# Final layer norm: statistics of alternate row tiles moved to the Scalar engine, with separate centred buffers for those tiles

A Trainium2 kernel in raw Bass, reviewed for correctness before it was run.

## The reference

~~~python
import jax, jax.numpy as jnp
from jax import lax
import numpy as np
D_MODEL = 1024
BATCH = 1
SEQ = 1024
DEPTH = 1
ML_WIDTH = D_MODEL // 2
ML_HEADS = 4
ML_HEAD_DIM = ML_WIDTH // ML_HEADS
ML_CHUNK = 128
G_WIDTH = D_MODEL // 4
G_HEADS = 4
G_HEAD_DIM = G_WIDTH // G_HEADS
G_CHUNK = 128
C_WIDTH = D_MODEL // 4
C_GROUPS = 4
CONV_WIDTH = 31
MIX_WIDTH = ML_WIDTH + G_WIDTH + C_WIDTH
P_IN = 4 * ML_WIDTH + 2 * ML_HEADS + 2 * G_WIDTH + 2 * C_WIDTH
N_EXPERTS = 16
N_GROUPS = 4
EXPERTS_PER_GROUP = N_EXPERTS // N_GROUPS
TOP_K = 2
D_EXPERT = D_MODEL // 2
DEEPNORM_ALPHA = (2.0 * DEPTH) ** 0.25
DEEPNORM_BETA = (8.0 * DEPTH) ** -0.25
LN_EPS = 1e-5
kernel_name = "hybrid_mlstm_gmlp_conv_groupmoe_deepnorm"
def layer_norm(x, w, b, eps=LN_EPS):
    xf = x.astype(jnp.float32)
    mu = xf.mean(-1, keepdims=True)
    var = jnp.square(xf - mu).mean(-1, keepdims=True)
    return ((xf - mu) * lax.rsqrt(var + eps) * w.astype(jnp.float32) + b.astype(jnp.float32)).astype(x.dtype)
def mlstm_chunkwise(q, k, v, i_pre, f_pre):
    B_, S_, H_, Dh = q.shape
    L = ML_CHUNK
    NC = S_ // L
    f32 = jnp.float32
    def chunks(t):
        return t.astype(f32).reshape(B_, NC, L, H_, -1).transpose(0, 3, 1, 2, 4)
    q_c = chunks(q)
    k_c = chunks(k) * (Dh ** -0.5)
    v_c = chunks(v)
    logi = i_pre.astype(f32).reshape(B_, NC, L, H_).transpose(0, 3, 1, 2)
    logf = jax.nn.log_sigmoid(f_pre.astype(f32)).reshape(B_, NC, L, H_).transpose(0, 3, 1, 2)
    b = jnp.cumsum(logf, axis=-1)
    g = b[..., -1]
    a = g[..., None] - b + logi
    def step(carry, xs):
        C, n, m = carry
        k_j, v_j, a_j, g_j = xs
        m_new = jnp.maximum(g_j + m, a_j.max(-1))
        w = jnp.exp(a_j - m_new[..., None])
        decay = jnp.exp(g_j + m - m_new)
        C_new = decay[..., None, None] * C + jnp.einsum('bhl,bhld,bhle->bhde', w, k_j, v_j)
        n_new = decay[..., None] * n + jnp.einsum('bhl,bhld->bhd', w, k_j)
        return (C_new, n_new, m_new), (C, n, m)
    init = (jnp.zeros((B_, H_, Dh, Dh), f32), jnp.zeros((B_, H_, Dh), f32), jnp.zeros((B_, H_), f32))
    xs = (jnp.moveaxis(k_c, 2, 0), jnp.moveaxis(v_c, 2, 0), jnp.moveaxis(a, 2, 0), jnp.moveaxis(g, 2, 0))
    _, (C_prev, n_prev, m_prev) = lax.scan(step, init, xs)
    C_prev = jnp.moveaxis(C_prev, 0, 2)
    n_prev = jnp.moveaxis(n_prev, 0, 2)
    m_prev = jnp.moveaxis(m_prev, 0, 2)
    causal = jnp.tril(jnp.ones((L, L), bool))
    log_d = jnp.where(causal, b[..., :, None] - b[..., None, :] + logi[..., None, :], -jnp.inf)
    log_inter = b + m_prev[..., None]
    m_row = jnp.maximum(log_inter, log_d.max(-1))
    p = jnp.einsum('bhcld,bhcsd->bhcls', q_c, k_c) * jnp.exp(log_d - m_row[..., None])
    w_inter = jnp.exp(log_inter - m_row)
    num = jnp.einsum('bhcls,bhcsd->bhcld', p, v_c) + w_inter[..., None] * jnp.einsum('bhcld,bhcde->bhcle', q_c, C_prev)
    den = p.sum(-1) + w_inter * jnp.einsum('bhcld,bhcd->bhcl', q_c, n_prev)
    h = num / jnp.maximum(jnp.abs(den), jnp.exp(-m_row))[..., None]
    return h.transpose(0, 2, 3, 1, 4).reshape(B_, S_, H_ * Dh)
def mixer(x, w_in, b_in, mlstm_norm_w, gmlp_norm_w, gmlp_norm_b, gmlp_ws, gmlp_bs,
          conv_w, conv_b, conv_norm_w, conv_norm_b, w_out):
    B_, S_, _ = x.shape
    proj = x @ w_in + b_in
    sizes = (ML_WIDTH,) * 4 + (ML_HEADS,) * 2 + (G_WIDTH,) * 2 + (C_WIDTH,) * 2
    q, k, v, o, i_pre, f_pre, gu, gv, ca, cb = jnp.split(proj, np.cumsum(sizes)[:-1].tolist(), axis=-1)
    heads = lambda t: t.reshape(B_, S_, ML_HEADS, ML_HEAD_DIM)
    h = mlstm_chunkwise(heads(q), heads(k), heads(v), i_pre, f_pre)
    hh = h.reshape(B_, S_, ML_HEADS, ML_HEAD_DIM)
    mu = hh.mean(-1, keepdims=True)
    var = jnp.square(hh - mu).mean(-1, keepdims=True)
    hh = ((hh - mu) * lax.rsqrt(var + 1e-6)).reshape(B_, S_, ML_WIDTH) * mlstm_norm_w.astype(jnp.float32)
    h_a = (jax.nn.sigmoid(o.astype(jnp.float32)) * hh).astype(x.dtype)
    u = jax.nn.gelu(gu)
    z = layer_norm(jax.nn.gelu(gv), gmlp_norm_w, gmlp_norm_b)
    z = z.reshape(B_, S_ // G_CHUNK, G_CHUNK, G_HEADS, G_HEAD_DIM)
    ws = gmlp_ws * jnp.tril(jnp.ones((G_CHUNK, G_CHUNK), gmlp_ws.dtype))
    z = jnp.einsum('hts,bcshd->bcthd', ws, z) + gmlp_bs.T[:, :, None]
    h_b = u * z.reshape(B_, S_, G_WIDTH)
    c = ca * jax.nn.sigmoid(cb)
    c = lax.conv_general_dilated(c, conv_w[:, None, :], window_strides=(1,),
                                 padding=[(CONV_WIDTH - 1, 0)],
                                 dimension_numbers=('NWC', 'WIO', 'NWC'),
                                 feature_group_count=C_WIDTH) + conv_b
    h_c = jax.nn.silu(layer_norm(c, conv_norm_w, conv_norm_b))
    return jnp.concatenate([h_a, h_b, h_c], axis=-1) @ w_out
def moe(x, router_w, router_b, w_gate, w_up, w_down):
    B_, S_, D_ = x.shape
    xt = x.reshape(B_ * S_, D_)
    s = jax.nn.sigmoid(xt.astype(jnp.float32) @ router_w.astype(jnp.float32))
    sel = s + router_b.astype(jnp.float32)
    gscore = lax.top_k(sel.reshape(-1, N_GROUPS, EXPERTS_PER_GROUP), 2)[0].sum(-1)
    gidx = jnp.argmax(gscore, axis=-1)
    in_group = (jnp.arange(N_EXPERTS) // EXPERTS_PER_GROUP)[None, :] == gidx[:, None]
    _, eidx = lax.top_k(jnp.where(in_group, sel, -jnp.inf), TOP_K)
    gate = jnp.take_along_axis(s, eidx, axis=1)
    gate = gate / gate.sum(-1, keepdims=True)
    combine = (jax.nn.one_hot(eidx, N_EXPERTS, dtype=jnp.float32) * gate[..., None]).sum(1).astype(x.dtype)
    out = jnp.zeros_like(xt)
    for e in range(N_EXPERTS):
        hid = jax.nn.silu(xt @ w_gate[e]) * (xt @ w_up[e])
        out = out + combine[:, e:e + 1] * (hid @ w_down[e])
    return out.reshape(B_, S_, D_)
def setup_inputs(seed: int = 0) -> dict:
    key = jax.random.key(seed)
    ks = jax.random.split(key, 24)
    f32 = jnp.float32
    nrm = lambda k, shape, scale: jax.random.normal(k, shape, f32) * scale
    L = DEPTH
    x = nrm(ks[0], (BATCH, SEQ, D_MODEL), 1.0)
    v_lo = 2 * ML_WIDTH
    w_in = nrm(ks[1], (L, D_MODEL, P_IN), D_MODEL ** -0.5)
    w_in = w_in.at[:, :, v_lo:v_lo + ML_WIDTH].multiply(DEEPNORM_BETA)
    f_lo = 4 * ML_WIDTH + ML_HEADS
    b_in = nrm(ks[2], (L, P_IN), 0.02).at[:, f_lo:f_lo + ML_HEADS].add(jnp.linspace(3.0, 6.0, ML_HEADS))
    mlstm_norm_w = 1.0 + nrm(ks[3], (L, ML_WIDTH), 0.02)
    gmlp_norm_w = 1.0 + nrm(ks[4], (L, G_WIDTH), 0.02)
    gmlp_norm_b = nrm(ks[5], (L, G_WIDTH), 0.02)
    gmlp_ws = nrm(ks[6], (L, G_HEADS, G_CHUNK, G_CHUNK), G_CHUNK ** -0.5)
    gmlp_bs = 1.0 + nrm(ks[7], (L, G_HEADS, G_CHUNK), 0.02)
    conv_w = nrm(ks[8], (L, CONV_WIDTH, C_WIDTH), CONV_WIDTH ** -0.5)
    conv_b = nrm(ks[9], (L, C_WIDTH), 0.02)
    conv_norm_w = 1.0 + nrm(ks[10], (L, C_WIDTH), 0.02)
    conv_norm_b = nrm(ks[11], (L, C_WIDTH), 0.02)
    w_out = nrm(ks[12], (L, MIX_WIDTH, D_MODEL), MIX_WIDTH ** -0.5 * DEEPNORM_BETA)
    ln1_w = 1.0 + nrm(ks[13], (L, D_MODEL), 0.02)
    ln1_b = nrm(ks[14], (L, D_MODEL), 0.02)
    router_w = nrm(ks[15], (D_MODEL, N_EXPERTS), D_MODEL ** -0.5)
    router_b = nrm(ks[16], (N_EXPERTS,), 0.01)
    w_gate = nrm(ks[17], (L, N_EXPERTS, D_MODEL, D_EXPERT), D_MODEL ** -0.5)
    w_up = nrm(ks[18], (L, N_EXPERTS, D_MODEL, D_EXPERT), D_MODEL ** -0.5)
    w_down = nrm(ks[19], (L, N_EXPERTS, D_EXPERT, D_MODEL), D_EXPERT ** -0.5 * DEEPNORM_BETA)
    ln2_w = 1.0 + nrm(ks[20], (L, D_MODEL), 0.02)
    ln2_b = nrm(ks[21], (L, D_MODEL), 0.02)
    return {"x": x, "w_in": w_in, "b_in": b_in, "mlstm_norm_w": mlstm_norm_w,
            "gmlp_norm_w": gmlp_norm_w, "gmlp_norm_b": gmlp_norm_b, "gmlp_ws": gmlp_ws, "gmlp_bs": gmlp_bs,
            "conv_w": conv_w, "conv_b": conv_b, "conv_norm_w": conv_norm_w, "conv_norm_b": conv_norm_b,
            "w_out": w_out, "ln1_w": ln1_w, "ln1_b": ln1_b, "router_w": router_w, "router_b": router_b,
            "w_gate": w_gate, "w_up": w_up, "w_down": w_down, "ln2_w": ln2_w, "ln2_b": ln2_b}
def reference(x, w_in, b_in, mlstm_norm_w, gmlp_norm_w, gmlp_norm_b, gmlp_ws, gmlp_bs,
              conv_w, conv_b, conv_norm_w, conv_norm_b, w_out, ln1_w, ln1_b, router_w, router_b,
              w_gate, w_up, w_down, ln2_w, ln2_b):
    for l in range(DEPTH):
        y = mixer(x, w_in[l], b_in[l], mlstm_norm_w[l], gmlp_norm_w[l], gmlp_norm_b[l], gmlp_ws[l], gmlp_bs[l],
                  conv_w[l], conv_b[l], conv_norm_w[l], conv_norm_b[l], w_out[l])
        x = layer_norm(DEEPNORM_ALPHA * x + y, ln1_w[l], ln1_b[l])
        y = moe(x, router_w, router_b, w_gate[l], w_up[l], w_down[l])
        x = layer_norm(DEEPNORM_ALPHA * x + y, ln2_w[l], ln2_b[l])
    return x
_drawn_inputs = setup_inputs
def setup_inputs(seed=0):
    import zlib
    import numpy as np
    out = dict(_drawn_inputs(seed))
    spreads = {}
    factors = {'mlstm_norm_w': 4.084,
     'gmlp_norm_w': 8.0,
     'gmlp_norm_b': 5.277,
     'gmlp_bs': 8.0,
     'conv_b': 2.928,
     'conv_norm_w': 4.363,
     'conv_norm_b': 4.345,
     'ln2_w': 2.952,
     'ln2_b': 2.749}
    for name, (base, spread) in spreads.items():
        noise = np.random.default_rng([zlib.crc32(name.encode()), seed]).standard_normal(out[name].shape)
        drawn = base * np.exp(spread * noise) if base else spread * noise
        out[name] = __import__('jax').numpy.asarray(drawn.astype(out[name].dtype))
    for name, factor in factors.items():
        out[name] = (out[name] * factor).astype(out[name].dtype)
    return out
~~~

## The kernel before

This version passed the check below.

Parts that the change does not touch are left out, as marked.

~~~python
from contextlib import ExitStack
import concourse.bass as bass
import numpy as np
from concourse import mybir
F32 = mybir.dt.float32
F32R = mybir.dt.float32r
I32 = mybir.dt.int32
BF16 = mybir.dt.bfloat16
ALU = mybir.AluOpType
AF = mybir.ActivationFunctionType
AX = mybir.AxisListType
P = 128
D = 1024
SEQ = 1024
KC = D // P
T = SEQ // P
HEADS = 4
DH = 128
MLW = HEADS * DH
GW = 256
GHD = GW // HEADS
CW = 256
TAPS = 31
NE = 16
NG = 4
EG = NE // NG
DE = 512
FC = DE // P
ALPHA = 2.0 ** 0.25
LN_EPS = 1e-5
ML_EPS = 1e-6
KSCALE = DH ** -0.5
NEG = -1.0e30
TILES_MAX = (2 * SEQ + NE * (P - 1)) // P
SMALL = 1160
UNITS = 12
C_Q, C_K, C_V, C_O, C_GATE = 0, MLW, 2 * MLW, 3 * MLW, 4 * MLW
C_GU = C_GATE + 2 * HEADS
C_GV = C_GU + GW
C_CA = C_GV + GW
GROUPS = [(C_GATE, 2 * HEADS + GW), (C_GV, GW), (C_CA, 2 * CW), (C_Q, MLW), (C_K, MLW), (C_V, MLW), (C_O, MLW)]
JOBS = 8
DH2 = DE // 2
PASSES = ((0, 0), (1, 0), (0, 1))
PRIMED = 1
ADDED = 32
# ... lines 47 to 68 left out
class Links:
    def __init__(self, eng, sem, name):
# ... lines 71 to 73 left out
        self.base = 0
    def done(self, ins):
        self.n += 1
        ins.then_inc(self.sem, 1)
        return self.base + self.n
    def link(self, ins):
        self.eng.wait_ge(self.sem, self.done(ins))
    def settle(self):
        if self.n:
# ... lines 83 to 85 left out
def hybrid_kernel(nc, x, w_in, b_in, mlstm_norm_w, gmlp_norm_w, gmlp_norm_b, gmlp_ws, gmlp_bs,
# ... lines 87 to 89 left out
    with ctx:
        def sb(name, shape, dt=F32):
            return ctx.enter_context(nc.sbuf_tensor(name, shape, dt))
        def sem(name):
            return ctx.enter_context(nc.semaphore(name))
        def dram(name, shape, dt=F32):
            return nc.dram_tensor(name, shape, dt, kind="Internal").ap()
# ... lines 97 to 111 left out
        WR = sb("split_weights", [P, 24576], F32R)
        XR = sb("split_rows", [P, 2, KC, P], F32R)
        HR = sb("split_hidden", [P, 2, FC, P], F32R)
# ... lines 115 to 126 left out
        NF = 9130
# ... lines 128 to 156 left out
        NC_ = T * HEADS
# ... lines 158 to 218 left out
        C = at("b", HEADS, DH + 1)
# ... lines 220 to 261 left out
        psum = ctx.enter_context(nc.psum_tensor("banks", [P, 8, 512], F32))
# ... lines 263 to 277 left out
        SMALL_LOADS = len(small_loads)
# ... lines 279 to 286 left out
        ev_out = [sem(f"spill{i}_stored") for i in range(4)]
        dve_own, act_own = sem("dve_own"), sem("act_own")
        ws_ready, ws_read = sem("ws_transposed"), sem("ws_copied")
        gv_stats, gv_rstd, z_ready, z_mixed, hb_ready, hb_out = (
# ... lines 291 to 298 left out
        kq_in, v_in, nm_in, og_hb_in, x_in = (
            [sem(f"{n}_loaded{b}") for b in range(2)] for n in ("kq", "v", "negM", "gate_hb", "x"))
        fin_std = sem("ln2_deviation")
        y_summed, taps_done = sem("out_projection_summed"), sem("taps_done")
        ones_col = sem("value_ones_column")
        kT_ps, kT_sb, nm_masked, e_sb, st_ps, pt_sb, ii_ps, inter_sb, num_sb, vw_sb, state_ps, c_sb = (
            sem(n) for n in ("k_transposed", "kT_copied", "negM_masked", "decays_ready", "scores_ready",
                             "weighted_scores_ready", "numerators_ready", "inter_scaled", "numerators_summed",
                             "weighted_v_ready", "state_products_ready", "state_updated"))
        h_stats, h_std, ha_ready, hT_ps, xr_hi, xr_lo, y_half = (
            sem(n) for n in ("head_stats", "head_deviation", "ha_ready", "h_transposed", "h_hi", "h_lo", "out_projected"))
        r_stats, r_std, x1_ready, x1_out, x1T_ps, x1T_sb, lg_ps, lg_read = (
            sem(n) for n in ("ln1_stats", "ln1_deviation", "x1_ready", "x1_stored", "x1_transposed", "x1T_copied",
                             "logits_ready", "logits_read"))
        ln1_in = sem("ln1_rows_loaded")
        rt_exp, dispatch_ready, rank_ps, hot_ready, tok_ps, tok_ready = (
            sem(n) for n in ("router_exp", "dispatch_ready", "ranks_ready", "one_hots_ready", "tokens_summed", "tokens_ready"))
        xw_hi, xw_lo, xw_used = sem("expert_hi"), sem("expert_lo"), sem("expert_units_used")
        idx_ready, xe_in, xeT_ps, xe_hi, xe_lo = (
            sem(n) for n in ("tile_tokens_ready", "rows_gathered", "rows_transposed", "rows_hi", "rows_lo"))
        rows_filled = sem("unused_rows_filled")
        gate_hot_ready, gate_sums_ps, gates_ready, sum_index_ready, out_idx_ready, acc_done = (
            sem(n) for n in ("gate_one_hots_ready", "slot_gates_summed", "slot_gates_ready", "sum_index_ready",
                             "tile_sums_ready", "sums_complete"))
        gate_ps, up_ps, sil_sb, hid_sb, hidT_ps, hr_hi, hr_lo, y_ps, y_sb, y_out = (
            sem(n) for n in ("gate_ready", "up_ready", "silu_ready", "hidden_ready", "hidden_transposed", "hidden_hi",
                             "hidden_lo", "down_ready", "down_copied", "down_stored"))
        acc_in = [sem(f"sums_loaded{i}") for i in range(T)]
        fin_stats, bias_ready, fin_diag, fin_ps, out_ready, stored = (
            sem(n) for n in ("ln2_stats", "bias_parts_ready", "ln2_scales_ready", "result_summed", "result_ready", "stored"))
        block = ctx.enter_context(nc.Block())
        waits_passed = sem("waits_passed")
        def wait_apart(eng, signal, count):
            eng.wait_ge(signal, count)
            eng.sem_inc(waits_passed, 1)
        def staged_unit(n):
            return stage[:, staged_slot(n), :]
        def staged_slot(n):
            return 8 + n if n < 4 else n % 8
        def staged_count(n):
            return 16 * (1 if n < 4 else n // 8 + (1 if n % 8 < 4 else 2))
        up_bank, hidT_bank = (1, 7), (6, 0)
        WORD = T ** (NE // 2) - 1
        BEFORE = [staged_count(28 + (u - 4) % 8) // 16 for u in range(8)] + [1] * 4
        def unit_source(e, u):
            if u < 8:
                return (gate_v, up_v)[u // 4][bass.ds(e, 1), :, 2 * (u % 4):2 * (u % 4) + 2, :].rearrange("e p k n -> p (e k) n")
            a, f = divmod(u - 8, 2)
            return down_v[bass.ds(e, 1), :, a, f, :].rearrange("e p n -> p (e n)")
        def unit_slot(u):
            return stage[:, u, :].rearrange("p (k n) -> p k n", k=2) if u < 8 else stage[:, u, :]
        def unit_split(u, part):
            if u < 8:
                return (wg, wu)[u // 4][:, part, 2 * (u % 4):2 * (u % 4) + 2, :]
            return wd[:, part, u - 8, :]
        def wait_unit_used(eng, u, e, g):
            if u % 4 == 3:
                eng.wait_ge((gate_ps, up_ps, y_ps)[u // 4], (2 * g + 2) if u // 4 == 1 else (g + 1))
            else:
                eng.wait_ge(xw_used, e * 9 + (u // 4) * 3 + u % 4 + 1)
        def each_tile(eng, regs, body, own=None):
# ... lines 360 to 372 left out
            def expert(e, more):
# ... lines 374 to 376 left out
                with eng.If(extra > 0):
                    with eng.Fori(0, extra):
                        one(e, False, more)
                one(e, True, more)
            with eng.Fori(0, NE - 1) as i:
                expert(eng.snap(i, min_val=0, max_val=NE - 2), True)
            expert(NE - 1, False)
            if own:
                own.settle()
            return eng.snap(g_reg, min_val=NE, max_val=TILES_MAX)
        def load_unit(sp, e, u):
            sp.dma_start(unit_slot(u), unit_source(e, u)).then_inc(st_full[u], 16)
        def sp_experts(sp):
            sp.wait_ge(hT_ps, T)
            for u in range(8):
                load_unit(sp, 0, u)
            sp.wait_ge(lg_ps, PRIMED + T)
            sp.wait_ge(x1_out, PRIMED + 32 * T)
            for u in range(8, UNITS):
                load_unit(sp, 0, u)
            with sp.Fori(1, NE) as i:
                e = sp.snap(i, min_val=1, max_val=NE - 1)
                for u in range(UNITS):
                    sp.wait_ge(xw_lo, UNITS * (e - 1) + u + 1)
                    load_unit(sp, e, u)
            sp.wait_ge(xw_lo, UNITS * NE)
            sp.wait_ge(acc_done, 1)
            for t in range(T):
                sp.dma_start(final(t), acc_dram[P + t * P:P + (t + 1) * P, :]).then_inc(acc_in[t], 16)
            for t in range(T):
                sp.wait_ge(out_ready, t + 1)
                sp.dma_start(out_tiles[t], final(t)).then_inc(stored, 16)
            sp.wait_ge(stored, 16 * T)
        def final(t):
            return arena[:, t * D:(t + 1) * D]
        bias_rows = whole[0:3, 0:D]
        bias_part = [arena[0:3, 8192 + i * 512:8192 + (i + 1) * 512].bitcast(BF16) for i in range(3)]
        bias_rest = arena[0:3, 9728:9728 + D]
        bias_sum = arena[0:3, 9728 + D:9728 + 2 * D]
        scales = [sil[:, i * P:(i + 1) * P] for i in range(2)]
        def pool_experts(pool, own):
            def gather(j, first=False):
                if not first:
                    pool.wait_ge(xe_in, 16 * j)
                pool.tensor_copy(tok1, tok[:, bass.ds(j, 1)]).then_inc(idx_ready, 1)
                if not first:
                    pool.wait_ge(xeT_ps, j)
                if first:
                    pool.wait_ge(idx_ready, 1)
                else:
                    wait_apart(pool, idx_ready, j + 1)
                pool.indirect_dma_start(out=xe, out_offset=None, in_=x1_dram,
                                        in_offset=bass.IndirectOffsetOnAxis(ap=tok1, axis=0)).then_inc(xe_in, 16)
            def add_rows(g):
                pool.wait_ge(y_out, ADDED + 16 * g)
                pool.tensor_copy(tok_out, tok_sums[:, bass.ds(g, 1)]).then_inc(out_idx_ready, 1)
                pool.wait_ge(y_sb, PRIMED + g + 1)
                wait_apart(pool, out_idx_ready, g + 1)
                pool.indirect_dma_start(out=acc_dram, out_offset=bass.IndirectOffsetOnAxis(ap=tok_out, axis=0), in_=ys,
                                        in_offset=None, compute_op=ALU.add).then_inc(y_out, 16)
            def body(e, g, last, more):
# ... lines 438 to 442 left out
            pool.wait_ge(tok_ready, 1)
            gather(0, True)
            gather(1)
            for i, src in enumerate((ln2_w[0], ln2_b[0])):
                pool.dma_start(ln2[:, i, :], src.partition_broadcast(P)).then_inc(y_out, 16)
            pool.wait_ge(sum_index_ready, 1)
            total = each_tile(pool, "pool", body)
# ... lines 450 to 453 left out
        def pe_experts(pe):
            pe.wait_ge(dispatch_ready, 1)
            n = T * NE
            flat = disp.rearrange("p t e -> p (t e)")
            pe.matmul(bank(0)[:, 0:n], stri, flat, start=True, stop=False)
            for j in range(1, T):
                pe.matmul(bank(0)[:, j * NE:n], ones_bf, flat[:, 0:n - j * NE], start=False, stop=(j == T - 1))
            for t in range(T):
                last = pe.matmul(bank(1)[:, 0:NE], ones_bf, disp[:, t, :], start=(t == 0), stop=(t == T - 1))
# ... lines 463 to 477 left out
            def body(e, g, last_tile, more):
# ... lines 479 to 502 left out
                for f in range(FC):
                    if f % 2 == 0:
                        pe.wait_ge(hr_lo, 2 * g + f // 2 + 1)
                    pe.wait_ge(xw_lo, e * UNITS + 8 + f + 1)
                    for i, (hx, hw) in enumerate(PASSES):
                        for half in range(2):
                            last = pe.matmul(bank(2 + half), HR[:, hx, f, :], wd[:, hw, f, half * 512:half * 512 + 512],
                                             start=(f == 0 and i == 0), stop=(f == FC - 1 and i == 2))
                    if last_tile and f < FC - 1:
                        last.then_inc(xw_used, 1)
                last.then_inc(y_ps, 1)
            pe.wait_ge(gate_hot_ready, 1)
            for i in range(2 * T):
                last = pe.matmul(bank(3)[:, 0:96], hot_lo[:, i, :], hot_gate[:, i, :], start=(i == 0), stop=(i == 2 * T - 1))
            last.then_inc(gate_sums_ps, 1)
            transpose_rows(0)
            each_tile(pe, "pe", body)
            pe.wait_ge(bias_ready, 1)
            for t in range(T):
                if t >= 3:
                    pe.wait_ge(out_ready, t - 2)
                for half in range(2):
                    pe.matmul(bank(2 * (t % 3) + half), ones_bf[0:3, :], bias_rows[:, half * 512:half * 512 + 512], start=True, stop=False)
                pe.wait_ge(fin_diag, t + 1)
                for half in range(2):
                    last = pe.matmul(bank(2 * (t % 3) + half), scales[t % 2], final(t)[:, half * 512:half * 512 + 512], start=False, stop=True)
                last.then_inc(fin_ps, 1)
        def act_experts(act, own):
            act.wait_ge(lg_read, PRIMED + T)
            act.activation(rt[:, 0], logits, AF.Exp, scale=-1.0).then_inc(rt_exp, 1)
            def split_hi(e, u, before):
                act.wait_ge(st_full[u], (e + (BEFORE[u] + 1)) * 16)
                if before:
                    wait_unit_used(act, u, *before)
                act.activation(unit_split(u, 0), unit_slot(u), AF.Copy).then_inc(xw_hi, 1)
            act.wait_ge(y_half, 2 * T)
            for u in range(8):
                split_hi(0, u, None)
            def rows_hi(j):
                act.wait_ge(xeT_ps, j + 1)
                act.activation(XR[:, 0], psum[:, 4:6, :].rearrange("p a (k n) -> p (a k) n", n=P), AF.Copy).then_inc(xe_hi, 1)
            rows_hi(0)
            for u in range(8, UNITS):
                split_hi(0, u, None)
            def hidden_hi(g, a):
                act.wait_ge(hidT_ps, 2 * g + a + 1)
                act.activation(HR[:, 0, 2 * a:2 * a + 2], bank(hidT_bank[a])[:, 0:DH2].rearrange("p (f n) -> p f n", f=2), AF.Copy).then_inc(hr_hi, 1)
            def body(e, g, last_tile, more):
                def split(*units):
                    if last_tile and more:
                        for u in units:
                            split_hi(e + 1, u, (e, g))
                act.wait_ge(gate_ps, g + 1)
                act.activation(sil, bank(0), AF.Silu).then_inc(sil_sb, 1)
                split(0, 1)
                hidden_hi(g, 0)
                split(2)
                hidden_hi(g, 1)
                split(3)
                act.wait_ge(up_ps, 2 * g + 2)
                rows_hi(g + 1)
                split(4, 5, 6, 7)
                act.wait_ge(y_ps, g + 1)
                act.wait_ge(y_out, ADDED + g * 16)
                act.activation(ys, psum[:, 2:4, :].rearrange("p a n -> p (a n)"), AF.Copy,
                               scale=gate_slot[:, bass.ds(g, 1)]).then_inc(y_sb, 1)
                split(8, 9, 10, 11)
            act.wait_ge(gates_ready, 1)
            each_tile(act, "act", body, own)
            def result(t):
                act.wait_ge(fin_ps, t + 1)
                act.activation(final(t), psum[:, 2 * (t % 3):2 * (t % 3) + 2, :].rearrange("p a n -> p (a n)"), AF.Copy).then_inc(out_ready, 1)
            for t in range(T):
                act.wait_ge(fin_stats, t + 1)
                act.activation(rs_f[:, t:t + 1], mv_f[:, t, 1:2], AF.Sqrt, bias=LN_EPS / ALPHA ** 2).then_inc(fin_std, 1)
                if t > 0:
                    result(t - 1)
            result(T - 1)
        def dve_experts(dve, own):
            def rtv(i):
                return rt[:, i]
            def grp(v):
                return v.rearrange("p t (g e) -> p (t g) e", g=NG)
            def over(v, n):
                return v.unsqueeze(2).to_broadcast([P, T, n])
            dve.tensor_copy(ones_bf, ones[:, :])
            dve.tensor_tensor(stri, tri[:, :], ident[:, :], ALU.subtract)
            dve.wait_ge(rt_exp, 1)
            dve.wait_ge(small_in, 16 * SMALL_LOADS)
            own.link(dve.tensor_scalar(rtv(0), rtv(0), 1.0, None, ALU.add))
            own.link(dve.reciprocal(rtv(0), rtv(0)))
            own.link(dve.tensor_tensor(rtv(1), rtv(0), rb.unsqueeze(1).to_broadcast([P, T, NE]), ALU.add))
            v = grp(rtv(1))
            dve.tensor_tensor(pairs[:, :, 0:3], v[:, :, 0:3], v[:, :, 1:4], ALU.add)
            dve.tensor_tensor(pairs[:, :, 3:5], v[:, :, 0:2], v[:, :, 2:4], ALU.add)
            own.link(dve.tensor_tensor(pairs[:, :, 5:6], v[:, :, 0:1], v[:, :, 3:4], ALU.add))
            own.link(dve.tensor_reduce(gsc.rearrange("p t g -> p (t g)"), pairs, AX.X, ALU.max))
            def first_max(dst, src, desc, n):
                own.link(dve.tensor_reduce(mx, src, AX.X, ALU.max))
                own.link(dve.tensor_tensor(dst, src, over(mx, n), ALU.is_equal))
                own.link(dve.tensor_tensor(dst, dst, desc.unsqueeze(1).to_broadcast([P, T, n]), ALU.mult))
# ... lines 604 to 611 left out
            own.link(dve.tensor_tensor(grp(rtv(2)), grp(rtv(1)), gflat.unsqueeze(2).to_broadcast([P, T * NG, EG]), ALU.mult))
            own.link(dve.tensor_scalar(gsel, gsel, 1.0, -NEG, ALU.subtract, ALU.mult))
            own.link(dve.tensor_tensor(grp(rtv(2)), grp(rtv(2)), gflat.unsqueeze(2).to_broadcast([P, T * NG, EG]), ALU.add))
            first_max(rtv(3), rtv(2), i_desc, NE)
# ... lines 616 to 625 left out
            own.link(dve.tensor_tensor_scan(cnt[:, 3, :], cnt[:, 2, :], cnt[:, 4, :], 0.0, ALU.add, ALU.add))
            own.link(dve.tensor_tensor(cnt[:, 4, :], cnt[:, 3, :], cnt[:, 2, :], ALU.subtract))
            own.link(dve.tensor_tensor(rtv(1), bank(0)[:, 0:T * NE].rearrange("p (t e) -> p t e", t=T),
                                       cnt[:, 4:5, :].to_broadcast([P, T, NE]), ALU.add))
# ... lines 630 to 658 left out
            own.link(dve.tensor_copy(gate_parts[:, 0], gflat2))
            own.link(dve.tensor_tensor(gate_rest, gflat2, gate_parts[:, 0], ALU.subtract))
            own.link(dve.tensor_copy(gate_parts[:, 1], gate_rest))
            own.link(dve.tensor_tensor(gate_parts[:, 2], gate_rest, gate_parts[:, 1], ALU.subtract))
            for i in range(3):
                last = dve.tensor_tensor(hot_gate[:, :, i * 32:(i + 1) * 32], hot_tile,
                                         gate_parts[:, i].unsqueeze(2).to_broadcast([P, 2 * T, 32]), ALU.mult)
            last.then_inc(gate_hot_ready, 1)
            def split_lo(e, u):
                dve.wait_ge(xw_hi, e * UNITS + u + 1)
                dve.tensor_tensor(unit_split(u, 1), unit_slot(u), unit_split(u, 0).bitcast(F32), ALU.subtract).then_inc(xw_lo, 1)
            def rows_lo(j):
                dve.wait_ge(xe_hi, j + 1)
                dve.tensor_tensor(XR[:, 1], psum[:, 4:6, :].rearrange("p a (k n) -> p (a k) n", n=P), XR[:, 0].bitcast(F32),
                                  ALU.subtract).then_inc(xe_lo, 1)
            for u in range(2):
                split_lo(0, u)
# ... lines 676 to 684 left out
            def hidden(g, a):
                half = slice(a * DH2, (a + 1) * DH2)
                dve.wait_ge(up_ps, 2 * g + a + 1)
                dve.wait_ge(sil_sb, g + 1)
                dve.tensor_tensor(hid[:, half], sil[:, half], bank(up_bank[a])[:, 0:DH2], ALU.mult).then_inc(hid_sb, 1)
            def hidden_lo(g, a):
                dve.wait_ge(hr_hi, 2 * g + a + 1)
                dve.tensor_tensor(HR[:, 1, 2 * a:2 * a + 2], bank(hidT_bank[a])[:, 0:DH2].rearrange("p (f n) -> p f n", f=2),
                                  HR[:, 0, 2 * a:2 * a + 2].bitcast(F32), ALU.subtract).then_inc(hr_lo, 1)
            def body(e, g, last_tile, more):
                def split(*units):
                    if last_tile and more:
                        for u in units:
                            split_lo(e + 1, u)
                hidden(g, 0)
                split(0)
                hidden_lo(g, 0)
                hidden(g, 1)
                split(1)
                hidden_lo(g, 1)
                split(2, 3)
                rows_lo(g + 1)
                split(4, 5, 6, 7, 8, 9, 10, 11)
            each_tile(dve, "dve", body, own)
            dve.wait_ge(y_out, ADDED)
            b, b_rest = ln2[0:3, 1, :], bias_rest
            own.link(dve.tensor_copy(bias_part[0], b))
            own.link(dve.tensor_tensor(b_rest, b, bias_part[0], ALU.subtract))
            own.link(dve.tensor_copy(bias_part[1], b_rest))
            own.link(dve.tensor_tensor(b_rest, b_rest, bias_part[1], ALU.subtract))
            own.link(dve.tensor_copy(bias_part[2], b_rest))
            own.link(dve.tensor_scalar(bias_sum, bias_part[0], ident[0:3, 0:1], None, ALU.mult))
            own.link(dve.scalar_tensor_tensor(bias_sum, bias_part[1], ident[0:3, 1:2], bias_sum, ALU.mult, ALU.add))
            dve.scalar_tensor_tensor(bias_rows, bias_part[2], ident[0:3, 2:3], bias_sum, ALU.mult, ALU.add).then_inc(bias_ready, 1)
            for t in range(T):
                dve.wait_ge(acc_in[t], 16)
                for i in range(2):
                    last = dve.bn_stats(st_c[:, i, :], final(t)[:, i * 512:(i + 1) * 512])
                wait_apart(dve, dve_own, own.done(last))
                dve.bn_aggr(mv_f[:, t, :], st_c).then_inc(fin_stats, 1)
                dve.wait_ge(fin_stats, t + 1)
                own.link(dve.scalar_tensor_tensor(final(t), final(t), mv_f[:, t, 0:1], ln2[:, 0, :], ALU.subtract, ALU.mult))
                r = rs_f[:, t:t + 1]
                dve.wait_ge(fin_std, t + 1)
                own.link(dve.reciprocal(r, r))
                if t >= 2:
                    dve.wait_ge(fin_ps, t - 1)
                dve.tensor_scalar(scales[t % 2], ident[:, :], r, None, ALU.mult).then_inc(fin_diag, 1)
        @block.sync
        def _(sp):
            def load_x_tile(t):
                sp.dma_start(stage[:, t, :], x_tiles[t]).then_inc(st_full[t], 16)
            load_x_tile(0)
            n = 0
            for c0, width in GROUPS:
                for u in range(4):
                    if 4 <= n < 12:
                        sp.wait_ge(xt_ready, n % 8 + 1)
                    elif n >= 12:
                        sp.wait_ge(w_lo, n - 8 + 1)
                    sp.dma_start(staged_unit(n)[:, 0:2 * width].rearrange("p (k n) -> p k n", k=2),
                                 win_v[:, 2 * u:2 * u + 2, c0:c0 + width]).then_inc(st_full[staged_slot(n)], 16)
                    n += 1
                if n == 4:
                    for t in range(1, T):
                        load_x_tile(t)
            for k in range(KC):
                sp.wait_ge(w_lo, n - 8 + 1)
# ... lines 753 to 885 left out
        def _(pe):
            pe.wait_ge(made, 2)
            def transpose_x(t):
# ... lines 889 to 894 left out
                last.then_inc(xt_ready, 1)
            def group(g, width, features, turn=0, first=False, jobs=range(JOBS)):
                for j in jobs:
                    if not (first and j < 4):
# ... lines 899 to 927 left out
            pe.matmul(bank(5)[:, 0:NC_], tri[:, :], gt[:, 2, :], start=True, stop=True)
            pe.matmul(bank(5)[:, NC_:2 * NC_], ones[:, :], gt[:, 2, :], start=True, stop=True).then_inc(g_sums, 1)
            group(2, GROUPS[2][1], True, turn=2)
            pe.wait_ge(g_u, 1)
# ... lines 932 to 939 left out
            for h in range(HEADS - 1):
                pe.matmul(bank((4, 6, 7)[h]), wsT[:, h, :], gvs[:, :, h * GHD:(h + 1) * GHD], start=True, stop=True).then_inc(z_mixed, 1)
            group(4, GROUPS[4][1], False)
            pe.wait_ge(hb_ready, 1)
            pe.matmul(bank(4), wsT[:, HEADS - 1, :], gvs[:, :, (HEADS - 1) * GHD:HEADS * GHD], start=True, stop=True).then_inc(z_mixed, 1)
            pe.wait_ge(g_m, 1)
            pe.matmul(bank(5)[:, 64:64 + 2 * NC_], ones[0:1, :], grow[0:1, 1:3, :], start=True, stop=True).then_inc(g_bc, 1)
            group(5, GROUPS[5][1], False)
            group(6, GROUPS[6][1], False, jobs=range(0, 1))
# ... lines 949 to 976 left out
            def numerators(ch):
                c, b = ch.c, ch.b
                pe.wait_ge(v_in[b], 16 * ch.r + 16)
                pe.wait_ge(ones_col, 1 if ch.n == 0 else 2)
                pe.wait_ge(pt_sb, c + 1)
                pe.wait_ge(c_sb, c + 1)
# ... lines 983 to 993 left out
            def state_products(ch):
# ... lines 995 to 999 left out
                last.then_inc(state_ps, 1)
            def out_projection(ch, half, ks):
                if half == 0:
                    pe.wait_ge(xr_lo, ch.c + 1)
                if ks[0] == 0 and ch.n >= 1:
                    pe.wait_ge(y_summed, 2 * ch.c - 1 + half)
                for k in ks:
                    if ch.n == 0 and half == 0:
# ... lines 1008 to 1069 left out
        def _(act):
            own = Links(act, act_own, "act_links")
            def x_hi(t):
                act.wait_ge(xt_ready, t + 1)
                b = 4 + 2 * (t % 2)
                act.activation(xT[:, 0, :, t * P:(t + 1) * P], psum[:, b:b + 2, :].rearrange("p a (k n) -> p (a k) n", n=P),
                               AF.Copy).then_inc(xt_hi, 1)
            def split_hi(g, u):
                n, width = 4 * g + u, GROUPS[g][1]
# ... lines 1079 to 1083 left out
                act.activation(wc[:, 0, 2 * u:2 * u + 2, 0:width],
                               staged_unit(n)[:, 0:2 * width].rearrange("p (k n) -> p k n", k=2), AF.Copy).then_inc(w_hi, 1)
            act.dma_start(*first_bias).then_inc(bias_in, 16)
            x_hi(0)
# ... lines 1088 to 1090 left out
            for g in range(2):
# ... lines 1092 to 1099 left out
                if g == 0:
                    own.link(act.activation(gt[:, 0, :].rearrange("p (t h) -> p t h", t=T), gates[:, :, HEADS:2 * HEADS], AF.Abs))
                    own.link(act.activation(gt[:, 0, :], gt[:, 0, :], AF.Exp, scale=-1.0))
                    act.activation(gt[:, 1, :], gt[:, 0, :], AF.Ln, bias=1.0).then_inc(g_ln, 1)
            for j in range(4):
                act.wait_ge(proj_read, 2 * JOBS + j + 1)
# ... lines 1106 to 1108 left out
            own.link(act.activation(rs_a, mv_a[:, :, 1], AF.Ln, bias=LN_EPS))
            act.activation(rs_a, rs_a, AF.Exp, scale=-0.5).then_inc(gv_rstd, 1)
            for u in range(4):
                split_hi(3, u)
# ... lines 1113 to 1121 left out
            act.wait_ge(g_nmT, 1)
            act.activation(gT[0:NC_, 2, :], bank(5)[0:NC_, 0:P], AF.Copy).then_inc(g_nm, 1)
            for j in range(1, 4):
                output_gate(j)
# ... lines 1126 to 1131 left out
            own.link(act.activation(cv[:, 0, :], psum[:, 6:8, :].rearrange("p a n -> p (a n)"), AF.Ln, scale=1.0 / CW, bias=LN_EPS))
            act.activation(cv[:, 0, :], cv[:, 0, :], AF.Exp, scale=-0.5).then_inc(cv_rstd, 1)
            def split_wout(ks):
                for k in ks:
                    n = 28 + k
                    act.wait_ge(st_full[staged_slot(n)], staged_count(n))
                    act.wait_ge(proj_done, JOBS * 7)
                    act.activation(wo[:, 0, k, :], staged_unit(n), AF.Copy).then_inc(w_hi, 1)
            def copy_kT(ch):
                act.wait_ge(kT_ps, ch.c + 1)
                act.activation(kT, bank(0).rearrange("p (h n) -> p h n", h=HEADS), AF.Copy).then_inc(kT_sb, 1)
            def decays(ch):
                act.wait_ge(nm_masked, ch.c + 1)
# ... lines 1145 to 1157 left out
            def deviation(dst, var, eps, stats, count, signal):
                act.wait_ge(stats, count)
                act.activation(dst, var, AF.Sqrt, bias=eps).then_inc(signal, 1)
            def copy_x1T(ch):
                act.wait_ge(x1T_ps, PRIMED + ch.c + 1)
                act.wait_ge(lg_ps, PRIMED + ch.c)
                act.activation(x1T, psum[:, 2:4, :].rearrange("p a n -> p (a n)"), AF.Copy).then_inc(x1T_sb, 1)
            def split_h(ch):
                hi = XRb[ch.b][:, 0]
# ... lines 1167 to 1170 left out
                act.activation(hi[:, 4:6, :], bank(1)[:, 0:256].rearrange("p (h n) -> p h n", h=2), AF.Copy)
                act.activation(hi[:, 6:8, :], acc[:, :, bass.ds(ch.c * P, P)], AF.Copy).then_inc(xr_hi, 1)
            def step(ch):
                n = ch.n
# ... lines 1175 to 1206 left out
        def _(dve):
            own = Links(dve, dve_own, "dve_links")
            own.link(dve.memset(gT[:, 2, :], 0.0))
            def x_lo(t):
                dve.wait_ge(xt_hi, t + 1)
                b = 4 + 2 * (t % 2)
                dve.tensor_tensor(xT[:, 1, :, t * P:(t + 1) * P], psum[:, b:b + 2, :].rearrange("p a (k n) -> p (a k) n", n=P),
                                  xT[:, 0, :, t * P:(t + 1) * P].bitcast(F32), ALU.subtract).then_inc(xt_lo, 1)
            def split_lo(g, u):
                n, width = 4 * g + u, GROUPS[g][1]
                dve.wait_ge(w_hi, n + 1)
                dve.tensor_tensor(wc[:, 1, 2 * u:2 * u + 2, 0:width],
                                  staged_unit(n)[:, 0:2 * width].rearrange("p (k n) -> p k n", k=2),
                                  wc[:, 0, 2 * u:2 * u + 2, 0:width].bitcast(F32), ALU.subtract).then_inc(w_lo, 1)
            x_lo(0)
            for u in range(4):
# ... lines 1223 to 1230 left out
            for g in range(2):
                for t in range(T):
# ... lines 1233 to 1246 left out
                    if g == 1 and t == 3:
                        dve.wait_ge(g_ln, 1)
                        dve.scalar_tensor_tensor(tab(2), f_pre, 0.0, tab(1), ALU.min, ALU.subtract).then_inc(g_logf, 1)
                if g == 0:
                    dve.wait_ge(small_in, 16 * SMALL_LOADS)
# ... lines 1252 to 1337 left out
            for g in range(3, 7):
                for j in range(JOBS):
# ... lines 1340 to 1351 left out
                    for _ in range(2 if j % 2 else 1):
                        if taps < TAPS:
                            dve.wait_ge(dve_own, tapped)
                            tapped = tap(taps)
                            taps += 1
                            if taps == TAPS:
                                dve.wait_ge(dve_own, tapped)
                                dve.sem_inc(taps_done, 1)
                    if g == 3 and j == 0:
# ... lines 1361 to 1389 left out
            def split_wout(ks):
                for k in ks:
                    dve.wait_ge(w_hi, 28 + k + 1)
                    dve.tensor_tensor(wo[:, 1, k, :], staged_unit(28 + k), wo[:, 0, k, :].bitcast(F32), ALU.subtract).then_inc(w_lo, 1)
            def weigh_scores(ch):
                v = nm[ch.b]
                dve.wait_ge(e_sb, ch.c + 1)
                dve.wait_ge(st_ps, ch.c + 1)
                dve.scalar_tensor_tensor(v, bank(1).rearrange("p (h n) -> p h n", h=HEADS), KSCALE, v, ALU.mult, ALU.mult).then_inc(pt_sb, 1)
            def residual1(ch, half):
                v = xin[ch.b][:, half * 512:half * 512 + 512]
                dve.wait_ge(x_in[ch.b], 16 * ch.r + 16)
                dve.wait_ge(y_half, 2 * ch.c + half + 1)
                dve.scalar_tensor_tensor(v, v, ALPHA, bank(6 + half), ALU.mult, ALU.add).then_inc(y_summed, 1)
            def statistics1(ch):
                dve.wait_ge(y_summed, 2 * ch.c + 2)
                for i in range(2):
                    last = dve.bn_stats(st_c[:, i, :], xin[ch.b][:, i * 512:(i + 1) * 512])
                wait_apart(dve, dve_own, own.done(last))
                dve.bn_aggr(mv_c, st_c).then_inc(r_stats, 1)
            def norm1(ch):
                v = xin[ch.b]
# ... lines 1412 to 1434 left out
            def divide(ch):
# ... lines 1436 to 1443 left out
                for h in range(HEADS):
                    last = dve.bn_stats(st_b[:, h, :], ha[:, h, :])
                wait_apart(dve, dve_own, own.done(last))
                for h in range(HEADS):
                    last = dve.bn_aggr(mv_b[:, h, :], st_b[:, h, :])
# ... lines 1449 to 1503 left out
_INS = ["x", "w_in", "b_in", "mlstm_norm_w", "gmlp_norm_w", "gmlp_norm_b", "gmlp_ws", "gmlp_bs", "conv_w", "conv_b",
        "conv_norm_w", "conv_norm_b", "w_out", "ln1_w", "ln1_b", "router_w", "router_b", "w_gate", "w_up", "w_down",
        "ln2_w", "ln2_b"]
def kernel(**inputs):
# ... lines 1508 to 1511 left out
    for name in _INS:
        a = np.ascontiguousarray(inputs[name])
        arrays[f"in_{name}"] = a
        args.append(nc.dram_tensor(f"in_{name}", a.shape, mybir.dt.from_np(a.dtype), kind="ExternalInput").ap())
    args.append(nc.dram_tensor("out_dram", (1, SEQ, D), F32, kind="ExternalOutput").ap())
# ... lines 1517 to 1520 left out
~~~

## The change

The last layer norm kept the Vector engine busy with bn_stats for all eight row tiles. Odd tiles now get their mean and sum of squares from two Scalar-engine passes with `accum_out`, while even tiles stay on bn_stats. The Vector engine still centres every tile and builds its diagonal scale. Odd tiles are centred into two alternating spare arena slots, so the Scalar engine can go on reading the original rows.

~~~diff
--- before.py
+++ after.py
@@ -323,10 +323,10 @@
         gate_ps, up_ps, sil_sb, hid_sb, hidT_ps, hr_hi, hr_lo, y_ps, y_sb, y_out = (
             sem(n) for n in ("gate_ready", "up_ready", "silu_ready", "hidden_ready", "hidden_transposed", "hidden_hi",
                              "hidden_lo", "down_ready", "down_copied", "down_stored"))
         acc_in = [sem(f"sums_loaded{i}") for i in range(T)]
-        fin_stats, bias_ready, fin_diag, fin_ps, out_ready, stored = (
-            sem(n) for n in ("ln2_stats", "bias_parts_ready", "ln2_scales_ready", "result_summed", "result_ready", "stored"))
+        fin_stats, fin_mean, fin_std_odd, fin_centred, bias_ready, fin_diag, fin_ps, out_ready, stored = (
+            sem(n) for n in ("ln2_stats", "ln2_means", "ln2_odd_deviation", "ln2_centred", "bias_parts_ready", "ln2_scales_ready", "result_summed", "result_ready", "stored"))
         block = ctx.enter_context(nc.Block())
         waits_passed = sem("waits_passed")
         def wait_apart(eng, signal, count):
             eng.wait_ge(signal, count)
@@ -408,8 +408,10 @@
                 sp.dma_start(out_tiles[t], final(t)).then_inc(stored, 16)
             sp.wait_ge(stored, 16 * T)
         def final(t):
             return arena[:, t * D:(t + 1) * D]
+        def centred(t):
+            return arena[:, 8192 + (t // 2 % 2) * D:8192 + (t // 2 % 2 + 1) * D] if t % 2 else final(t)
         bias_rows = whole[0:3, 0:D]
         bias_part = [arena[0:3, 8192 + i * 512:8192 + (i + 1) * 512].bitcast(BF16) for i in range(3)]
         bias_rest = arena[0:3, 9728:9728 + D]
         bias_sum = arena[0:3, 9728 + D:9728 + 2 * D]
@@ -523,10 +525,11 @@
                     pe.wait_ge(out_ready, t - 2)
                 for half in range(2):
                     pe.matmul(bank(2 * (t % 3) + half), ones_bf[0:3, :], bias_rows[:, half * 512:half * 512 + 512], start=True, stop=False)
                 pe.wait_ge(fin_diag, t + 1)
+                pe.wait_ge(fin_centred, t + 1)
                 for half in range(2):
-                    last = pe.matmul(bank(2 * (t % 3) + half), scales[t % 2], final(t)[:, half * 512:half * 512 + 512], start=False, stop=True)
+                    last = pe.matmul(bank(2 * (t % 3) + half), scales[t % 2], centred(t)[:, half * 512:half * 512 + 512], start=False, stop=True)
                 last.then_inc(fin_ps, 1)
         def act_experts(act, own):
             act.wait_ge(lg_read, PRIMED + T)
             act.activation(rt[:, 0], logits, AF.Exp, scale=-1.0).then_inc(rt_exp, 1)
@@ -571,13 +574,28 @@
             each_tile(act, "act", body, own)
             def result(t):
                 act.wait_ge(fin_ps, t + 1)
                 act.activation(final(t), psum[:, 2 * (t % 3):2 * (t % 3) + 2, :].rearrange("p a n -> p (a n)"), AF.Copy).then_inc(out_ready, 1)
-            for t in range(T):
-                act.wait_ge(fin_stats, t + 1)
+            def deviation2(t):
+                act.wait_ge(fin_stats, t // 2 + 1)
                 act.activation(rs_f[:, t:t + 1], mv_f[:, t, 1:2], AF.Sqrt, bias=LN_EPS / ALPHA ** 2).then_inc(fin_std, 1)
-                if t > 0:
-                    result(t - 1)
+            def minus_mean(t):
+                act.wait_ge(acc_in[t], 16)
+                act.activation(ys, final(t), AF.Copy, scale=-1.0 / D, accum_out=mv_f[:, t, 0:1]).then_inc(fin_mean, 1)
+            def deviation_of_squares(t):
+                act.wait_ge(fin_mean, t // 2 + 1)
+                own.link(act.activation(ys, final(t), AF.Square, bias=mv_f[:, t, 0:1], accum_out=mv_f[:, t, 1:2]))
+                act.activation(rs_f[:, t:t + 1], mv_f[:, t, 1:2], AF.Sqrt, scale=1.0 / D, bias=LN_EPS / ALPHA ** 2).then_inc(fin_std_odd, 1)
+            minus_mean(1)
+            deviation2(0)
+            deviation_of_squares(1)
+            for t in range(2, T, 2):
+                minus_mean(t + 1)
+                result(t - 2)
+                deviation2(t)
+                deviation_of_squares(t + 1)
+                result(t - 1)
+            result(T - 2)
             result(T - 1)
         def dve_experts(dve, own):
             def rtv(i):
                 return rt[:, i]
@@ -716,17 +734,23 @@
             own.link(dve.tensor_scalar(bias_sum, bias_part[0], ident[0:3, 0:1], None, ALU.mult))
             own.link(dve.scalar_tensor_tensor(bias_sum, bias_part[1], ident[0:3, 1:2], bias_sum, ALU.mult, ALU.add))
             dve.scalar_tensor_tensor(bias_rows, bias_part[2], ident[0:3, 2:3], bias_sum, ALU.mult, ALU.add).then_inc(bias_ready, 1)
             for t in range(T):
-                dve.wait_ge(acc_in[t], 16)
-                for i in range(2):
-                    last = dve.bn_stats(st_c[:, i, :], final(t)[:, i * 512:(i + 1) * 512])
-                wait_apart(dve, dve_own, own.done(last))
-                dve.bn_aggr(mv_f[:, t, :], st_c).then_inc(fin_stats, 1)
-                dve.wait_ge(fin_stats, t + 1)
-                own.link(dve.scalar_tensor_tensor(final(t), final(t), mv_f[:, t, 0:1], ln2[:, 0, :], ALU.subtract, ALU.mult))
+                if t % 2 == 0:
+                    dve.wait_ge(acc_in[t], 16)
+                    for i in range(2):
+                        last = dve.bn_stats(st_c[:, i, :], final(t)[:, i * 512:(i + 1) * 512])
+                    wait_apart(dve, dve_own, own.done(last))
+                    dve.bn_aggr(mv_f[:, t, :], st_c).then_inc(fin_stats, 1)
+                    dve.wait_ge(fin_stats, t // 2 + 1)
+                    dve.scalar_tensor_tensor(centred(t), final(t), mv_f[:, t, 0:1], ln2[:, 0, :], ALU.subtract, ALU.mult).then_inc(fin_centred, 1)
+                else:
+                    dve.wait_ge(fin_mean, t // 2 + 1)
+                    if t >= 5:
+                        dve.wait_ge(fin_ps, t - 3)
+                    dve.scalar_tensor_tensor(centred(t), final(t), mv_f[:, t, 0:1], ln2[:, 0, :], ALU.add, ALU.mult).then_inc(fin_centred, 1)
                 r = rs_f[:, t:t + 1]
-                dve.wait_ge(fin_std, t + 1)
+                dve.wait_ge((fin_std, fin_std_odd)[t % 2], t // 2 + 1)
                 own.link(dve.reciprocal(r, r))
                 if t >= 2:
                     dve.wait_ge(fin_ps, t - 1)
                 dve.tensor_scalar(scales[t % 2], ident[:, :], r, None, ALU.mult).then_inc(fin_diag, 1)
~~~

## The check

The check is the build for the chip, then a run in the instruction-level simulator with its race detector on. The run must end, and the outputs must be finite and agree with the reference within bounds. The ways it can end:

A. it passes
B. a data race: two accesses to the same memory (SBUF, PSUM or DRAM) that nothing orders, a PSUM bank conflict among them
C. a semaphore race: a wait that different increments can meet, or an increment or clear that is not ordered with a wait and can change what the wait sees
D. deadlock or hang: instructions wait on each other for ever, whether the build finds the cycle, the simulator stops, or the run times out
E. NaN or inf turns up in an output or on the way
F. wrong values: finite, but they differ from the reference by more than the check allows
G. a read of memory that was never written or still holds another tile's data, or an access out of bounds
H. the build refuses the kernel: no space, an operand or instruction that the hardware rules do not allow, or a check of the builder such as low-precision accumulation
I. the chip stops the program with an error

## The review, before the run

**Spare arena slots (`centred`, odd t).** Tiles 1 and 5 use columns 8192..9215, and tiles 3 and 7 use 9216..10239.
- Capacity: `bias_sum` already reaches column 11776, so the slots are in bounds.
- - Earlier contents: in the last layer norm the old code wrote only partitions 0:3 here, and the new code writes all 128. The definition of `arena` is not shown. SP waits `xw_lo, UNITS * NE` before loading `final(t)`, which suggests `arena` is the staging buffer. Fin_mean sits behind acc_in, hence behind that wait and `acc_done`.
- Bias scratch: `bias_part[0]`, `bias_part[1]` and `bias_rest` are last read by linked instructions. `bias_part[2]` (9216..9727) is read by the unlinked op that signals `bias_ready`. Tile 3 is the first to overwrite it. At t=2 Vector waits `fin_ps` 1, and PE issued that only after `bias_ready`. Ordered.
- Reuse: tile 5 waits `fin_ps, t - 3` = 2, so matmul 1 is done. Tile 7 waits 4, so matmul 3 is done.

**`final(t)`.**
- Odd tiles are read by two ACT passes and by the Vector centring, then overwritten by `result(t)` after fin_ps t+1. PE waits `pe.wait_ge(fin_centred, t + 1)` first, so the Vector read is done. The Square is linked and the Copy is waited through fin_mean.
- Even tiles are still centred in place. Dropping `own.link` there is covered by fin_centred.
- Vector does not wait acc_in for odd tiles. It inherits the order through fin_mean, because `minus_mean` waits `acc_in[t]`.

**`ys` as discard output.** Its last reader is the Pool add-DMA. ACT writes it only after acc_in, which follows acc_done. Copy to Square is ordered by the fin_mean wait, and Square to the next Copy by `own.link`. `ys` is live together with the expert weights, stage, `sil` and `ln2`, so it cannot alias those. An alias with `mv_f`, `rs_f` or `st_c` cannot be excluded from the text shown.

**Counts.**
- fin_stats, fin_std, fin_mean and fin_std_odd each get four increments and are waited at `t // 2 + 1` = 1..4.
- fin_centred and fin_diag get eight, waited at t+1.
- ACT emits results 0,1 | 2,3 | 4,5 | 6,7 in order, so `out_ready` keeps its meaning for SP and for PE's bank reuse.

**Deadlock trace.**
- Before its loop ACT does mean 1, deviation 0 and squares 1. That lets Vector finish tiles 0 and 1.
- Trip t=2: result 0 needs fin_ps 1, which needs only tile 0. deviation2(2) needs fin_stats 2, which comes after Vector's tile 1, already released by fin_std_odd 1.
- Trip t=6: result 4 needs PE tile 4, which waits out_ready 2, already given. deviation2(6) needs Vector past tile 5, which waits fin_ps 2, fin_std_odd 3 and fin_ps 4. All of these come from earlier ACT steps. No cycle.

**Same-tile statistics.** The Square accumulator writes `mv_f[:, t, 1:2]` while Vector reads `mv_f[:, t, 0:1]`. The bytes are disjoint.

**Numerics.** Copy with scale -1/D accumulates to minus the mean. Square with that bias accumulates to D times the variance. Sqrt with `scale=1.0 / D` and the existing bias matches the even path. Vector uses `ALU.add` with the negated mean, so the sign is right. The Trainium skill page on ScalarE activation tables says the accumulator output sums the fp32 results along the free dim, which is what both passes need. The two-pass variance is well conditioned.

**PSUM.** The bank rotation is unchanged. PE still reaches tile 1's banks only after fin_diag 1, which follows acc_in[0] and therefore the last expert reads.

**ACT links after the expert loop.** `own.link` is newly used on ACT there. Vector uses the same class after the same `each_tile`, whose tail calls `own.settle()`.

**Least trusted:** the `ys` discard writes, because its placement is hidden, and then the link base on ACT.

Chances: A 0.85, B 0.04, C 0.02, D 0.02, E 0.01, F 0.03, G 0.01, H 0.02, I 0.00.

Forecast: A.

## The result

The version passed the check. It also gave the right result on a Trainium2 chip.

## Which parts matter

Each of these was run through the same check:

- the change without its part at lines 527 to 528 (from `for half in range(2):`) of the kernel before: gave wrong values ("output 0 (1, 1024, 1024): relative error 4.679e-01 (under 2e-2 is asked for); farthest at (0, 1006, 599): 4.777146816253662 for 14.329712867736816")
- the change without its part at lines 575 to 579 (from `for t in range(T):`) of the kernel before: deadlocked ("DeadlockException: Deadlock detected! / simulate(): machine quiescent with 19 timeline(s) still parked — deadlock: /   core 0 I-3947: parked on SemWait { wait: SyncWait { sync_type: semaphore, id: 247, ant_name: Some("ln2_scales_ready"), wait_mode: sem_ge_imm, wait_value: Some(2), wait_reg: None }, receive_overhead_ns: 12 }")
- the change without its part at lines 720 to 728 (from `dve.wait_ge(acc_in[t], 16)`) of the kernel before: failed with a data race ("RaceCondition: Single-core race (core 0) / WRITE(small) without proper synchronization with prior op READ(small) which is Activation instruction #522, but this WRITE is only synchronized with Activation instructions through #521. / Prior Instruction I-4868 : ACT Activation wait:S[ln2_means]>=1 out=[dt.float32@work_set+5120:[[9130, 128], [1, 1024]], dt.float32@small_set+530:[[1160, 128], [1, 1]]] in=[dt.float32@arena_set+1024:[[14400, 128], [1, 1024]], dt.float32@small_set+529:[[1160, 128], [1, 1]], 1, 0] func=ActivationFunctionType.Square  update:S[act_o")

## Why

The change moves three things together: who computes the statistics of odd tiles, where the centred rows go, and what the matmul reads. Each of the three runs with a part left out fails in a different way.

**Matmul operand.** For odd t, Vector writes the centred rows to a spare slot and `final(t)` keeps the raw sums. The matmul must therefore take `centred(t)`. With that part left out, the run gave wrong values. The farthest element was in row 1006, and 1006 // 128 = 7, an odd tile. Multiplying the raw rows by the diagonal skips both the mean and the `ln2_w` factor, which fits 4.777 against 14.33.

**ACT order.** With the ACT part left out, ACT runs its old loop. For its second tile that loop waits for `fin_stats` 2. Vector's code after tile 0 is tile 1, which opens with `dve.wait_ge(fin_mean, t // 2 + 1)`. Nothing increments `fin_mean` any more, so Vector never reaches tile 2, where it would raise `fin_stats` to 2. PE stands at tile 1 on `pe.wait_ge(fin_diag, t + 1)`, the printed wait of 2 on `ln2_scales_ready`. In the full version, `minus_mean(1)`, `deviation2(0)` and `deviation_of_squares(1)` run before any `result`. In each later trip, what `result(t - 2)` waits for on PE needs Vector work that earlier ACT steps have already released.

**Statistics storage.** `bn_aggr(mv_f[:, t, :], st_c)` writes both columns of a tile. In the full version it runs only for even t, so ACT alone writes the odd entries of `mv_f`. With the Vector part left out, the detector reported a write to the small buffer against ACT's Square. That Square reads `arena_set+1024`, which is `final(1)`, and takes its bias at `small_set+529`. The report orders the write only through ACT instruction #521, one before the Square. The writer is not named. The restored `bn_aggr` of tile 1 fits: Vector had then waited only for `fin_std` 1, which `deviation2(0)` signals just before the Square.

**Accumulators used by the same engine.** The Square takes `mv_f[:, t, 0:1]` as bias after `act.wait_ge(fin_mean, t // 2 + 1)`. The Sqrt reads the sum of squares after `own.link(...)`. The Trainium skill page on VectorE perf modes reports that a ScalarE accumulator output used as the next instruction's scale is read stale without a semaphore. Removing either wait was not run.

**Spare slots and `ys`.** The report places `ys` at `work_set+5120`, apart from the small buffer that holds `mv_f` and from the arena. The slots are used again by tiles 5 and 7. The guard `dve.wait_ge(fin_ps, t - 3)` asks for 2 and 4, but Vector has already waited for `fin_ps` 3 at t=4 and 5 at t=6. The counts show the guard to be spare; leaving it out was not run.

**Numerics.** Minus the mean enters through `ALU.add`, and `scale=1.0 / D` turns the sum of squares into the variance. A slip in the scale would give wrong values on odd tiles (not run).

**Not settled.** No run isolates `pe.wait_ge(fin_centred, t + 1)`. The report for the cut that restores `final(t)` does not show whether this wait went with it. No run isolates the link count on ACT after `each_tile` either.

## On a chip

The Trainium skill page on ScalarE activation LUTs gives sqrt a loose error budget. Here the version also gave the right result on a Trainium2 chip, for the inputs of that run only.

## The review in hindsight

The forecast was right. The deciding step was the deadlock trace: it put ACT's three opening steps before the loop and checked `result(0)`, `deviation2(2)`, `result(4)` and `deviation2(6)` against what Vector and PE had already been given. The run without the ACT part shows that Vector depends on the new ACT steps; no run tests their order.

Two small gaps remain. The paragraph on same-tile statistics compared the Square's accumulator write only with Vector's read of the mean. It did not say that `bn_aggr` writes both columns of `mv_f` and must therefore stay off odd tiles, and the race in the run without the Vector part fits that point.

The review also rested slot reuse on the `t - 3` guard. The waits `dve.wait_ge(fin_ps, t - 1)` at t=4 and t=6 already ask for more. The conclusion holds either way.

Its least trusted place, the `ys` discard writes, turned out safe; the race report places `ys` in `work_set`, apart from `mv_f`.

## What to carry to other kernels

When part of a loop's work moves to another engine, check that the old engine no longer writes the moved results: a leftover statistics write over a buffer the new engine reads is a data race where nothing orders the two. Follow the result to its consumer as well, because a matmul still pointed at the old buffer can give finite but wrong rows, as it did here. Then put each engine's waits in code order and check that the new producer signals before it first waits on something downstream; a partner loop left unchanged can deadlock, as the old ACT loop did here.
